# Output-phase normalisation pipelined over two buffers, with the attention-to-output hand-over, prompt steps and last convolution stores reordered

A Trainium2 kernel in raw Bass, reviewed for correctness before it was run.

## The reference

~~~python
import math
import jax, jax.numpy as jnp
from jax import lax
import numpy as np
D_MODEL = 1024
BATCH = 1
SEQ = 128
DEPTH = 1
DEC_BATCH = 1
DEC_SEQ = 2048
PAST_LEN = 128
GRID_W = 64
D_MIX = D_MODEL
D_ATT = D_MIX // 2
D_CONV = D_MIX - D_ATT
HEAD_DIM = 64
V_DIM = 2 * HEAD_DIM
N_ATT_HEADS = D_ATT // V_DIM
CONV_W = 3
ROPE_FREQS = HEAD_DIM // 4
ROPE_BASE = 10000.0
Q_BLOCK = 128
EPS = 1e-6
SPLITS = (D_ATT, D_ATT, D_ATT, D_ATT, D_CONV, D_CONV, D_CONV, D_CONV)
D_IN = sum(SPLITS)
kernel_name = "hymba_diffattn_shortconv_dit_step"
def _rms(x, w):
    xf = x.astype(jnp.float32)
    y = xf * lax.rsqrt(jnp.mean(xf * xf, axis=-1, keepdims=True) + EPS)
    return (y * w.astype(jnp.float32)).astype(x.dtype)
def _modulation(cvec, w_ada, b_ada):
    m = jax.nn.silu(cvec) @ w_ada + b_ada
    return jnp.split(m, 3, axis=-1)
def _lambda_init(layer):
    return 0.8 - 0.6 * math.exp(-0.3 * layer)
def _axial_rope_tables(n):
    rows = n // GRID_W
    t = jnp.arange(rows * GRID_W)
    row = (t // GRID_W).astype(jnp.float32)
    col = (t % GRID_W).astype(jnp.float32)
    inv = 1.0 / (ROPE_BASE ** (jnp.arange(ROPE_FREQS, dtype=jnp.float32) / ROPE_FREQS))
    ang_r = row[:, None] * inv
    ang_c = col[:, None] * inv
    shp = (1, n, 1, 1, ROPE_FREQS)
    return (jnp.cos(ang_r).reshape(shp), jnp.sin(ang_r).reshape(shp),
            jnp.cos(ang_c).reshape(shp), jnp.sin(ang_c).reshape(shp))
def _rope_half(x, cos, sin):
    x1, x2 = jnp.split(x, 2, axis=-1)
    cos = cos.astype(x.dtype)
    sin = sin.astype(x.dtype)
    return jnp.concatenate([x1 * cos - x2 * sin, x2 * cos + x1 * sin], axis=-1)
def _apply_axial_rope(x, tables):
    cos_r, sin_r, cos_c, sin_c = tables
    xr, xc = jnp.split(x, 2, axis=-1)
    return jnp.concatenate([_rope_half(xr, cos_r, sin_r), _rope_half(xc, cos_c, sin_c)], axis=-1)
def _diff_attention(q, k, v, lam):
    b, nq = q.shape[0], q.shape[1]
    nblk = nq // Q_BLOCK
    qb = q.reshape(b, nblk, Q_BLOCK, N_ATT_HEADS, 2, HEAD_DIM).swapaxes(0, 1)
    scale = HEAD_DIM ** -0.5
    def one(qblk):
        s = jnp.einsum('bqhmd,bkhmd->bhmqk', qblk, k).astype(jnp.float32) * scale
        p = jax.nn.softmax(s, axis=-1)
        a = p[:, :, 0] - lam * p[:, :, 1]
        return jnp.einsum('bhqk,bkhe->bqhe', a.astype(v.dtype), v)
    out = lax.map(one, qb)
    return out.swapaxes(0, 1).reshape(b, nq, N_ATT_HEADS, V_DIM)
def _short_conv(u, w, b):
    up = jnp.pad(u, ((0, 0), (1, 1), (0, 0)))
    return up[:, :-2] * w[0] + up[:, 1:-1] * w[1] + up[:, 2:] * w[2] + b
def _project(x, shift, scale, norm_w, w_in, q_norm_w, k_norm_w):
    b, n = x.shape[0], x.shape[1]
    h = _rms(x, norm_w) * (1 + scale) + shift
    z = h @ w_in
    idx = list(np.cumsum(SPLITS)[:-1])
    q, k, v, g_att, cb, cc, ch, g_conv = jnp.split(z, idx, axis=-1)
    q = _rms(q.reshape(b, n, N_ATT_HEADS, 2, HEAD_DIM), q_norm_w)
    k = _rms(k.reshape(b, n, N_ATT_HEADS, 2, HEAD_DIM), k_norm_w)
    v = v.reshape(b, n, N_ATT_HEADS, V_DIM)
    return q, k, v, g_att, cb, cc, ch, g_conv
def _finish(x, att, g_att, cb, cc, ch, g_conv, gate, subln_w, conv_w, conv_b, w_out, lam_init):
    b, n = x.shape[0], x.shape[1]
    att = _rms(att, subln_w) * (1.0 - lam_init)
    att = att.reshape(b, n, D_ATT) * jax.nn.silu(g_att)
    conv = cb * _short_conv(cc * ch, conv_w, conv_b) * jax.nn.silu(g_conv)
    y = jnp.concatenate([att, conv], axis=-1) @ w_out
    return x + gate * y
def setup_inputs(seed: int = 0) -> dict:
    key = jax.random.key(seed)
    ks = jax.random.split(key, 20)
    f = jnp.float32
    nrm = lambda k, s, sc: jax.random.normal(k, s, f) * sc
    return {
        "x_prompt": nrm(ks[0], (BATCH, SEQ, D_MODEL), 1.0),
        "x_sample": nrm(ks[1], (DEC_BATCH, DEC_SEQ, D_MODEL), 1.0),
        "cache_k": nrm(ks[2], (DEC_BATCH, DEPTH, PAST_LEN, N_ATT_HEADS, 2, HEAD_DIM), 1.0),
        "cache_v": nrm(ks[3], (DEC_BATCH, DEPTH, PAST_LEN, N_ATT_HEADS, V_DIM), 1.0),
        "c": nrm(ks[4], (DEC_BATCH, D_MODEL), 1.0),
        "c_ctx": nrm(ks[5], (D_MODEL,), 1.0),
        "norm_w": 1.0 + nrm(ks[6], (DEPTH, D_MODEL), 0.02),
        "w_ada": nrm(ks[7], (DEPTH, D_MODEL, 3 * D_MODEL), 0.5 * D_MODEL ** -0.5),
        "b_ada": nrm(ks[8], (DEPTH, 3 * D_MODEL), 0.02),
        "w_in": nrm(ks[9], (DEPTH, D_MODEL, D_IN), D_MODEL ** -0.5),
        "q_norm_w": 1.0 + nrm(ks[10], (DEPTH, HEAD_DIM), 0.02),
        "k_norm_w": 1.0 + nrm(ks[11], (DEPTH, HEAD_DIM), 0.02),
        "lambda_q1": nrm(ks[12], (DEPTH, HEAD_DIM), 0.1),
        "lambda_k1": nrm(ks[13], (DEPTH, HEAD_DIM), 0.1),
        "lambda_q2": nrm(ks[14], (DEPTH, HEAD_DIM), 0.1),
        "lambda_k2": nrm(ks[15], (DEPTH, HEAD_DIM), 0.1),
        "subln_w": 1.0 + nrm(ks[16], (DEPTH, V_DIM), 0.02),
        "conv_w": nrm(ks[17], (DEPTH, CONV_W, D_CONV), CONV_W ** -0.5),
        "conv_b": nrm(ks[18], (DEPTH, D_CONV), 0.02),
        "w_out": nrm(ks[19], (DEPTH, D_MIX, D_MODEL), D_MIX ** -0.5),
    }
def reference(x_prompt, x_sample, cache_k, cache_v, c, c_ctx, norm_w, w_ada, b_ada, w_in,
              q_norm_w, k_norm_w, lambda_q1, lambda_k1, lambda_q2, lambda_k2, subln_w,
              conv_w, conv_b, w_out):
    rope = _axial_rope_tables(x_sample.shape[1])
    xp = x_prompt
    xs = x_sample
    new_k = []
    new_v = []
    for i in range(DEPTH):
        lam_init = _lambda_init(i)
        lam = (jnp.exp(jnp.sum(lambda_q1[i].astype(jnp.float32) * lambda_k1[i].astype(jnp.float32)))
               - jnp.exp(jnp.sum(lambda_q2[i].astype(jnp.float32) * lambda_k2[i].astype(jnp.float32)))
               + lam_init)
        sh_c, sc_c, ga_c = _modulation(c_ctx, w_ada[i], b_ada[i])
        q, k, v, g_att, cb, cc, ch, g_conv = _project(xp, sh_c, sc_c, norm_w[i], w_in[i],
                                                      q_norm_w[i], k_norm_w[i])
        new_k.append(k)
        new_v.append(v)
        att = _diff_attention(q, k, v, lam)
        xp = _finish(xp, att, g_att, cb, cc, ch, g_conv, ga_c, subln_w[i], conv_w[i], conv_b[i],
                     w_out[i], lam_init)
        sh, sc, ga = _modulation(c, w_ada[i], b_ada[i])
        q, k, v, g_att, cb, cc, ch, g_conv = _project(xs, sh[:, None], sc[:, None], norm_w[i],
                                                      w_in[i], q_norm_w[i], k_norm_w[i])
        q = _apply_axial_rope(q, rope)
        k = _apply_axial_rope(k, rope)
        k_all = jnp.concatenate([k, cache_k[:, i].astype(k.dtype)], axis=1)
        v_all = jnp.concatenate([v, cache_v[:, i].astype(v.dtype)], axis=1)
        att = _diff_attention(q, k_all, v_all, lam)
        xs = _finish(xs, att, g_att, cb, cc, ch, g_conv, ga[:, None], subln_w[i], conv_w[i],
                     conv_b[i], w_out[i], lam_init)
    new_cache_k = jnp.stack(new_k, axis=1)
    new_cache_v = jnp.stack(new_v, axis=1)
    return (xp, xs, new_cache_k, new_cache_v)
_drawn_inputs = setup_inputs
def setup_inputs(seed=0):
    import zlib
    import numpy as np
    out = dict(_drawn_inputs(seed))
    spreads = {}
    factors = {'cache_k': 8.0,
     'cache_v': 8.0,
     'norm_w': 2.843,
     'q_norm_w': 8.0,
     'k_norm_w': 2.739,
     'lambda_q1': 8.0,
     'lambda_k1': 4.597,
     'lambda_q2': 64.0,
     'lambda_k2': 8.0,
     'subln_w': 64.0,
     'conv_b': 26.682}
    for name, (base, spread) in spreads.items():
        noise = np.random.default_rng([zlib.crc32(name.encode()), seed]).standard_normal(out[name].shape)
        drawn = base * np.exp(spread * noise) if base else spread * noise
        out[name] = __import__('jax').numpy.asarray(drawn.astype(out[name].dtype))
    for name, factor in factors.items():
        out[name] = (out[name] * factor).astype(out[name].dtype)
    return out
~~~

## The kernel before

This version passed the check below.

Parts that the change does not touch are left out, as marked.

~~~python
import math
from contextlib import ExitStack
import numpy as np
import concourse.bass as bass
from concourse import mybir
F32 = mybir.dt.float32
F32R = mybir.dt.float32r
ALU = mybir.AluOpType
ACT = mybir.ActivationFunctionType
AX = mybir.AxisListType
P = 128
D = 1024
DJ = D // P
SAMPLE, PROMPT, CACHE = 2048, 128, 128
T = SAMPLE + PROMPT
KEYS = SAMPLE + CACHE
KCOLS = KEYS + PROMPT
H = 4
HD = 64
N = 512
TG = T // N
GROUPS = [(g * N, N) for g in range(TG)] + [(SAMPLE, PROMPT)]
NG = len(GROUPS)
XG = 256
XGROUPS = [(g * XG, XG) for g in range(SAMPLE // XG)] + [(SAMPLE, PROMPT)]
KT = KEYS // P
TILES = T // P
EPS = 1e-6
LAM_INIT = 0.8 - 0.6 * math.exp(-0.3 * 0)
BANKS = 5
QK_UNITS = 2 * NG
CV = 5
CV_UNITS = CV * NG
QT = SAMPLE // P
ITS = H * QT // 4
TGROUPS = [(0, 4), (4, 4), (8, 4), (12, 4), (16, 1)]
PIECES = [(0, 1024), (1024, SAMPLE), (SAMPLE, KEYS)]
S_COMB, S_TR, S_PV, S_OUT = 2, 3, 5, 7
NT = H * QT
# ... lines 40 to 43 left out
def hymba_layer(nc, a):
    spill = {}
    for name, shape in (("k", [H, 2, P, KCOLS]), ("q", [H, 2, P, T]), ("v", [H, P, KT + 1, 2, P]),
                        ("ga", [H, P, T]), ("cv", [H, 2, P, T]), ("att", [H, P, T])):
        spill[name] = nc.dram_tensor(f"spill_{name}", shape, F32, kind="Internal").ap()
    ctx = ExitStack()
    with ctx:
        def sb(name, shape, dt=F32, c=ctx):
            return c.enter_context(nc.sbuf_tensor(name, shape, dt))
        def sem(name):
            return ctx.enter_context(nc.semaphore(name))
        ps = ctx.enter_context(nc.psum_tensor("ps", [P, 8, N], F32))
# ... lines 56 to 95 left out
            stp = sb("stp", [P, 4, 2 * H], F32, bctx)
            qp = sb("qp", [P, 2, 2 * H, P], F32R, bctx)
            kp = sb("kp", [P, 2 * H, P], F32R, bctx)
            vp = sb("vp", [P, H, 2, P], F32R, bctx)
            ep = sb("ep", [P, 2 * H * P], F32, bctx)
            ap_ = sb("ap", [P, H * P], F32, bctx)
            atp = sb("atp", [P, 2, H, P], F32R, bctx)
            pro = sb("pro", [P, H * P], F32, bctx)
        with ExitStack() as cctx:
            worw = sb("worw", [P, 2, DJ, P], F32, cctx)
            atr = sb("atr", [P, H, N], F32, cctx)
            sb("pad0", [P, 2 * KEYS - 2 * DJ * P - H * N], F32, cctx)
            wo = sb("wo", [P, DJ, 2, DJ, P], F32R, cctx)
            gar = sb("gar", [P, H, N], F32, cctx)
            yo = sb("yo", [P, 4, N], F32, cctx)
            csq = sb("csq", [P, N], F32, cctx)
            cstd = sb("cstd", [P, N], F32, cctx)
            crs = sb("crs", [P, N], F32, cctx)
            cy = sb("cy", [P, N], F32, cctx)
            sb("pad1", [P, 1376], F32, cctx)
            mix = sb("mix", [P, 2, 2, DJ, N], F32R, cctx)
            xr = sb("xr", [P, 2, DJ, N], F32, cctx)
        xs = scr[:, 0:4096].rearrange("p (b j t) -> p b j t", b=2, j=DJ)
        xsq = scr[:, 4096:6144].rearrange("p (j t) -> p j t", j=DJ)
        xstd, xrstd = scr[:, 6144:6400], scr[:, 6400:6656]
        vraw = scr[:, 4352:4864]
        vhi, vlo = scr[:, 6656:7168], scr[:, 7168:7680]
        cosT, sinT = scr[:, 0:T], scr[:, T:2 * T]
        qsq, qhi, qlo = ([scr[:, 2 * T + (2 * i + b) * N:2 * T + (2 * i + b + 1) * N] for b in range(2)] for i in range(3))
        qrs, qzn, qt1, qt2 = ([qx[:, 2 * i + b] for b in range(2)] for i in range(4))
        sig = scr[:, 0:2 * N].rearrange("p (b n) -> p b n", b=2)
        gs, ccs, cc_, chi, clo = (scr[:, i * N:(i + 1) * N] for i in range(2, 7))
        ub = scr[:, 7 * N:7 * N + SAMPLE + 2]
        up = scr[:, 7 * N + SAMPLE + 2:7 * N + SAMPLE + 2 + PROMPT + 2]
        g0 = 7 * N + SAMPLE + PROMPT + 4
# ... lines 131 to 223 left out
        V_UNITS = TILES
        QK0 = V_UNITS
        CV0 = V_UNITS + H * QK_UNITS
        ALL = CV0 + H * CV_UNITS
        XN = len(XGROUPS)
        CHUNKS = 32
        QKC, CVC = 4, 12
        CV_SLOT = [4, 1, 2, 3, 0]
        CV_RAW = [0, 1, 0, 1, 0]
# ... lines 233 to 242 left out
        def _(sp):
# ... lines 244 to 266 left out
            for hl, src in ((0, vhi), (1, vlo)):
                sp.dma_start(spill["v"][:, :, KT - 1, hl, :].rearrange("h p e -> p h e"),
                             src.rearrange("p (h e) -> p h e", h=H)).then_inc(stored, 16)
            load_ada(3)
            sp.dma_start(xs[:, 1], a["xT"][:, :, XG:2 * XG]).then_inc(s_x[1], 16)
# ... lines 272 to 278 left out
            for g in range(1, XN + 1):
# ... lines 280 to 290 left out
                for t in v_tiles(g):
                    sp.wait_ge(hi_ready, 2 + t + 1)
                    sp.wait_ge(z_used, t + 1)
                    for hl, src in ((0, vhi), (1, vlo)):
                        sp.dma_start(spill["v"][:, :, t if t < TILES - 1 else KT, hl, :].rearrange("h p e -> p h e"),
                                     src.rearrange("p (h e) -> p h e", h=H)).then_inc(stored, 16)
            sp.wait_ge(nv_ready, 1)
            sp.dma_start(a["new_v"], vraw).then_inc(aux_stored, 16)
            for h in range(H):
                for u in range(QK_UNITS):
# ... lines 301 to 304 left out
                    if u == 7:
                        sp.wait_ge(w_lo, 7 + 2 * h)
                        load_w(8 + 2 * h, 0)
                    sp.wait_ge(q_hi, QK_UNITS * h + u + 1)
                    if u == NG - 1:
                        sp.dma_start(a["new_k"][h], qt1[u % 2][:, 0:n]).then_inc(aux_stored, 16)
                    sp.wait_ge(q_lo, QK_UNITS * h + u + 1)
                    dst = spill["k"] if u < NG else spill["q"]
                    col = c0 if u != NG - 1 else KEYS
                    for hl, src in ((0, qhi), (1, qlo)):
                        sp.dma_start(dst[h, hl, :, col:col + n], src[u % 2][:, 0:n]).then_inc(q_stored[u % 2], 16)
            def load_q(t, head, col):
                for ver in range(2):
                    for hl in range(2):
                        half = HD * (hl ^ ver)
                        sp.dma_start(f32(qb[half:half + HD, t, ver]),
                                     spill["q"][head, hl, :, col:col + P].rearrange("(m d) t -> d m t", m=2))\
                            .then_inc(s_q[t], 16)
            def load_k(head):
                for hl in range(2):
                    sp.dma_start(f32(kb[HD * hl:HD * hl + HD, head % 2]),
                                 spill["k"][head, hl, :, 0:KEYS].rearrange("(m d) t -> d m t", m=2)).then_inc(s_k, 16)
            def load_v(head, part):
                j0, j1 = (0, 9) if part == 0 else (9, KT)
                sp.dma_start(f32(vb[:, j0:j1]), spill["v"][head, :, j0:j1]).then_inc(s_v[part], 16)
            def load_prompt():
                for head in range(H):
                    for hl in range(2):
                        for ver in range(2):
                            half = HD * (hl ^ ver)
                            sp.dma_start(f32(qp[half:half + HD, ver, 2 * head:2 * head + 2]),
                                         spill["q"][head, hl, :, SAMPLE:T].rearrange("(m d) t -> d m t", m=2))\
                                .then_inc(s_p, 16)
                        sp.dma_start(f32(kp[HD * hl:HD * hl + HD, 2 * head:2 * head + 2]),
                                     spill["k"][head, hl, :, KEYS:KCOLS].rearrange("(m d) t -> d m t", m=2))\
                            .then_inc(s_p, 16)
                sp.dma_start(f32(vp[:]), spill["v"][:, :, KT].rearrange("h p l e -> p h l e")).then_inc(s_p, 16)
            def start_attention():
                sp.wait_ge(z_mm, ALL)
                sp.wait_ge(stored, 32 * (2 + V_UNITS))
                for i in range(2):
                    sp.wait_ge(q_stored[i], 32 * H * QK_UNITS // 2)
                load_q(0, 0, 0)
                load_k(0)
                for t in range(1, 4):
                    load_q(t, 0, t * P)
                load_v(0, 0)
                load_v(0, 1)
            for f in range(H):
                c = CVC + CV * f
                for tg in range(NG):
                    c0, n = GROUPS[tg]
                    if tg == 0:
                        sp.wait_ge(w_lo, c + 2)
                        load_w(c + 3, 1)
                        sp.wait_ge(w_lo, c + 3)
                        load_w(c + 4, 0)
                        if f + 1 < H:
                            sp.wait_ge(w_lo, c + 5)
                            load_w(c + 5, 0)
                            load_w(c + 6, 1)
                    sp.wait_ge(z_used, CV0 + CV_UNITS * f + CV * tg + 1)
                    sp.dma_start(spill["ga"][f, :, c0:c0 + n], gs[:, 0:n]).then_inc(aux_stored, 16)
                    if f == H - 1 and tg == TG:
                        start_attention()
                    for tc in ([] if tg == 0 else [tg - 1] if tg < TG else [TG - 1, TG]):
                        c0, n = GROUPS[tc]
                        sp.wait_ge(cvc, 4 + 6 * (NG * f + tc) + 6)
                        for hl, src in ((0, chi), (1, clo)):
                            sp.dma_start(spill["cv"][f, hl, :, c0:c0 + n], src[:, 0:n]).then_inc(stored, 16)
                if f + 1 < H:
                    sp.wait_ge(w_lo, c + 6)
                    load_w(c + 7, 0)
            sp.wait_ge(stored, 32 * (2 + V_UNITS + H * NG))
            sp.wait_ge(aux_stored, 16 * (1 + H + H * NG))
            load_prompt()
            def load_wo(n):
                wait(sp, c_wlo, n - 1)
                sp.dma_start(worw[:, n % 2], a["w_out"][n]).then_inc(c_raw[n % 2], 16)
            for it in range(ITS):
                head = it // 4
                for t in range(4):
                    sp.wait_ge(s_pair, 4 * (4 * it + t + 1))
                    if it == 4 * (H - 1) and t == 0:
                        load_wo(0)
                        load_wo(1)
                    if it % 4 == 0 and t == 0 and head + 1 < H:
                        load_k(head + 1)
                    if it % 4 == 0 and head > 0 and t == 3:
# ... lines 394 to 400 left out
            def loads(tg):
                c0, n = GROUPS[tg]
                par = tg % 2
                wait(sp, c_lo, 4 * tg)
                if tg == 0:
                    sp.wait_ge(t_mm, 5 * NT)
                if tg < TG:
                    for i in range(2):
                        sp.wait_ge(att_stored[i], 16 * (ITS - 4 + tg + 1))
                else:
                    sp.wait_ge(aux_stored, 16 * (1 + H + H * NG + 1))
                sp.dma_start(atr[:, :, 0:n], spill["att"][:, :, c0:c0 + n].rearrange("h p t -> p h t")).then_inc(c_at, 16)
                sp.dma_start(gar[:, :, 0:n], spill["ga"][:, :, c0:c0 + n].rearrange("h p t -> p h t")).then_inc(c_at, 16)
                wait(sp, pv_mm, (NT - 2, NT, 0, 0, 0)[tg])
                wait(sp, o_mm, DJ * (tg - 1))
                for hl in range(2):
                    sp.dma_start(f32(mix[:, par, hl, H:DJ, 0:n]),
                                 spill["cv"][:, hl, :, c0:c0 + n].rearrange("f p t -> p f t")).then_inc(c_mix[par], 16)
                wait(sp, o_used, DJ * (tg - 1))
                if tg == 0:
                    sp.wait_ge(pv_mm, NT)
                    sp.wait_ge(aux_stored, 16 * (1 + H + H * NG + 1))
                    for i in range(2):
# ... lines 424 to 438 left out
        def _(pool):
            pool.memset(eps[:], EPS).then_inc(zr_ready, 1)
            pool.memset(lamc[:, 0:1], 1.0).then_inc(p_t1, 1)
            pool.wait_ge(s_rope, 16)
            def qk_unit(h, u, unit=True, lo=True):
                k = QK_UNITS * h + u
                b = u % 2
                if unit:
# ... lines 447 to 453 left out
                    wait(pool, q_lo, k - 1)
                    pool.tensor_tensor(t1, qzn[b][:, 0:n], cosT[:, cols], ALU.mult).then_inc(p_t1, 1)
                    pool.wait_ge(sh_ready, k + 1)
                    pool.tensor_tensor(t2, t2, sinT[:, cols], ALU.mult).then_inc(p_t2, 1)
# ... lines 458 to 507 left out
        def _(pe):
# ... lines 509 to 593 left out
            def prompt_product():
                pe.wait_ge(pr_v, 8)
                for h in range(H):
                    for i, (l, r) in enumerate(((0, 0), (0, 1), (1, 0))):
                        mm = pe.matmul(ps[:, 3, h * P:(h + 1) * P], vp[:, h, l], atp[:, r, h],
                                       start=(i == 0), stop=(i == 2))
                mm.then_inc(pr_mm, 1)
            def transposes(n, t, g):
                j0, cnt = TGROUPS[g]
                if g == 0:
                    pe.wait_ge(a_ready, 2 * (n + 1))
                    pe.wait_ge(a1_ready, n + 1)
                wait(pe, t_lo, 5 * n + g - 1 if g in (2, 3) else 5 * n if g == 4 else 5 * (n - 1) + g + 3)
                for i in range(cnt):
                    mm = pe.transpose(trbank(g)[:, i * P:(i + 1) * P], e0[:, t, (j0 + i) * P:(j0 + i + 1) * P], ident)
                mm.then_inc(t_mm, 1)
            def product(b, half, part):
                js = (range(0, 9), range(9, KT))[half]
                todo = [(j, l, r) for j in js for l, r in ((0, 0), (0, 1), (1, 0))]
# ... lines 613 to 617 left out
                if part == 3:
                    mm.then_inc(pv_mm, 1)
            def scores(it, t, out, m, k0, k1):
                for ver in range(2):
# ... lines 622 to 626 left out
                return mm
            def step(it, t, sc=True, tr=True, tr_last=True, pv=True):
                n = 4 * it + t
                for p in range(4):
# ... lines 631 to 642 left out
                    if pv:
                        half = 1 - t % 2
                        b = 0 if t in (1, 2) else 1
                        if p == 1 - half:
                            pe.wait_ge(s_v[half], 16 * ((it + (2 if t == 0 else 3)) // 4))
                            if half == 0:
                                pe.wait_ge(t_lo, 5 * (n - 4) + 3)
                                wait(pe, att_evac, 2 * it - (2 if t == 1 else 1))
                            else:
                                pe.wait_ge(t_lo, 5 * (n - 4))
# ... lines 653 to 655 left out
                    if sc and p == 1:
                        wait(pe, expc_done, n)
                        wait(pe, t_lo, 5 * (n - S_TR))
                        scores(it, t, ps[:, 4, 0:P], 0, SAMPLE, KEYS)
                        scores(it, t, ps[:, 4, P:2 * P], 1, SAMPLE, KEYS).then_inc(s_ctx, 1)
            pe.wait_ge(z_used, ALL)
            for it in range(2):
                for t in range(4):
                    n = 4 * it + t
                    step(it, t, tr=n >= S_TR, tr_last=n > S_TR, pv=n >= S_PV)
            with pe.Fori(2, ITS) as it:
                for t in range(4):
                    step(it, t)
            prompt_scores()
            for n in range(NT, NT + S_PV):
                step(n // 4, n % 4, sc=False, tr=n < NT + S_TR, tr_last=n <= NT + S_TR)
                if n == NT + 1:
                    prompt_transposes()
                if n == NT + 2:
                    prompt_product()
            def csums(k, n):
                pe.wait_ge(c_sq, k + 1)
                wait(pe, c_std, k - 1)
                pe.matmul(ps[:, 6 + k % 2, 0:n], ones, csq[:, 0:n], start=True, stop=True).then_inc(c_sum, 1)
            for h in range(H):
                csums(h, GROUPS[0][1])
            for tg in range(NG):
                c0, n = GROUPS[tg]
                for o in range(DJ):
                    k = DJ * tg + o
                    if tg == 0:
                        pe.wait_ge(c_wlo, o + 1)
                    if o == 0:
                        pe.wait_ge(c_mix[tg % 2], 32 * (tg // 2 + 1))
                    wait(pe, o_used, k - 3)
                    for half, js in ((0, range(H, DJ)), (1, range(H))):
                        if o == 0 and half == 1:
                            pe.wait_ge(c_lo, H * (tg + 1))
                        for i, (l, r) in enumerate(((0, 0), (0, 1), (1, 0))):
                            for j in js:
                                mm = pe.matmul(ps[:, k % 4, 0:n], wo[:, o, l, j], mix[:, tg % 2, r, j, 0:n],
                                               start=(half == 0 and i == 0 and j == H),
                                               stop=(half == 1 and i == 2 and j == H - 1))
                    mm.then_inc(o_mm, 1)
                    if o % 2 and tg + 1 < NG:
                        csums(H * (tg + 1) + o // 2, GROUPS[tg + 1][1])
        @block.scalar
        def _(act):
            act.wait_ge(s_const, 48)
            act.activation(sc[:].rearrange("p j v -> p (j v)"), c_in, ACT.Silu).then_inc(sc_ready, 1)
            act.wait_ge(lam_ch, 2)
            act.activation(lamt[:, 2:4], lamt[:, 0:2], ACT.Exp).then_inc(lam_e, 1)
            act.wait_ge(s_craw, 16)
            act.activation(r32(vhi), vraw, ACT.Copy).then_inc(hi_ready, 1)
            def w_split(c, buf, slot, ordinal):
                act.wait_ge(s_raw[buf], 16 * (ordinal + 1))
                act.activation(w[:, slot, 0], raw[:, buf], ACT.Copy).then_inc(w_hi, 1)
            def v_hi(t):
                act.wait_ge(z_mm, t + 1)
                act.wait_ge(stored, 32 * (2 + t))
                act.activation(r32(vhi), ps[:, t % BANKS, :], ACT.Copy).then_inc(hi_ready, 1)
            def x_square(g):
                n = XGROUPS[g][1]
                act.wait_ge(s_x[g % 2], 16 * (g // 2 + 1))
                wait(act, sum_mm, g)
                if g == 0:
                    act.wait_ge(lo_ready, 2)
                act.activation(xsq[:, :, 0:n], xs[:, g % 2, :, 0:n], ACT.Square).then_inc(sq_ready, 1)
            def mod_copy(hf):
                act.wait_ge(mod_mm, hf + 1)
                act.activation(modr[0:2, hf * N:(hf + 1) * N], ps[0:2, hf % BANKS, :], ACT.Copy).then_inc(mod_cp, 1)
            act.wait_ge(s_craw, 32)
            act.wait_ge(stored, 32)
            act.activation(r32(vhi), vraw, ACT.Copy).then_inc(hi_ready, 1)
            mod_copy(0)
            x_square(0)
# ... lines 732 to 767 left out
            for t in v_tiles(XN):
                v_hi(t)
            act.wait_ge(stored, 32 * (2 + V_UNITS))
            act.wait_ge(aux_stored, 16)
            def qk_unit(h, u, sq=True, root=True, hi=True):
                k = QK_UNITS * h + u
                b = u % 2
# ... lines 775 to 830 left out
            def prompt_out():
# ... lines 832 to 834 left out
                act.dma_start(spill["att"][:, :, SAMPLE:T].rearrange("h p t -> p h t"),
                              pro[:].rearrange("p (h t) -> p h t", h=H)).then_inc(aux_stored, 16)
            def wo_hi(n):
                act.wait_ge(c_raw[n % 2], 16 * (n // 2 + 1))
                act.activation(wo[:, n, 0], worw[:, n % 2], ACT.Copy).then_inc(c_whi, 1)
            def tr_hi(n, t, g):
                j0, cnt = TGROUPS[g]
# ... lines 842 to 844 left out
                act.activation(at[:, t // 2, 0, j0:j0 + cnt, (t % 2) * P:(t % 2 + 1) * P],
                               trbank(g).rearrange("p (j q) -> p j q", j=cnt), ACT.Copy).then_inc(t_hi, 1)
            def step(it, t, sc=True, scale=True, tr=True, tr_last=True, out=True):
                n = 4 * it + t
                b = t % 2
                for p in range(4):
# ... lines 851 to 875 left out
                    if out and p == 0:
                        pb = 1 if t == 1 else 0
                        pair = 2 * it - (3 if t == 1 else 2)
                        act.wait_ge(pv_mm, n - S_PV)
                        wait(act, att_stored[pb], 16 * (it - (2 if t == 1 else 1)))
                        act.activation(atto[:, pb], ps[:, 7, pb * 2 * P:(pb + 1) * 2 * P], ACT.Copy).then_inc(att_evac, 1)
                        act.wait_ge(att_evac, pair + 1)
                        u = it - (2 if t == 1 else 1)
# ... lines 884 to 891 left out
                    if p == 1 and scale:
                        act.wait_ge(coef_done, n)
                        k0, k1 = PIECES[1]
                        act.activation(e0[:, (t - 1) % 4, k0:k1], e0[:, (t - 1) % 4, k0:k1], ACT.Copy,
                                       scale=stt[:, 1 - b, 7, 1:2]).then_inc(e0_done, 1)
                if sc:
                    act.wait_ge(d_done, n + 1)
                    act.activation(stt[:, b, 3, :], stt[:, b, 2, :], ACT.Exp).then_inc(f_done, 1)
            for it in range(3):
                for t in range(4):
                    n = 4 * it + t
                    step(it, t, scale=n >= 1, tr=n >= S_TR, tr_last=n > S_TR, out=n >= S_OUT and t % 2 == 1)
            with act.Fori(3, ITS) as it:
                for t in range(4):
                    step(it, t, out=t % 2 == 1)
            for n in range(NT, NT + S_OUT - 1):
                step(n // 4, n % 4, sc=False, scale=n == NT, tr=n < NT + S_TR, tr_last=n <= NT + S_TR,
                     out=n % 2 == 1)
                if n == NT:
                    for o in range(3):
                        wo_hi(o)
                    prompt_exp()
                if n == NT + 1:
                    prompt_hi()
                if n == NT + 2:
                    prompt_out()
                    act.wait_ge(a_ready, 2 * NT)
                    act.wait_ge(a1_ready, NT)
                    act.wait_ge(t_mm, 5 * (NT - 1))
                    for o in range(3, DJ):
                        wo_hi(o)
            def norm(tg, h):
                n = GROUPS[tg][1]
                k = H * tg + h
                if h == 0:
                    act.wait_ge(c_at, 32 * (tg + 1))
                wait(act, c_sum, k)
                act.activation(csq[:, 0:n], atr[:, h, 0:n], ACT.Square).then_inc(c_sq, 1)
                act.wait_ge(c_sum, k + 1)
                wait(act, c_rs, k)
                act.activation(cstd[:, 0:n], ps[:, 6 + k % 2, 0:n], ACT.Sqrt, scale=1.0 / P, bias=eps[:])\
                    .then_inc(c_std, 1)
                act.wait_ge(c_y2, k + 1)
                wait(act, o_mm, DJ * (tg - 1))
                act.activation(mix[:, tg % 2, 0, h, 0:n], cy[:, 0:n], ACT.Copy).then_inc(c_hi, 1)
            for tg in range(NG):
                for h in range(H):
                    norm(tg, h)
        @block.vector
        def _(dve):
            dve.wait_ge(s_const, 48)
            for i in range(2):
                dve.tensor_tensor_reduce(lamj[:, i], lamv[:, 2 * i], lamv[:, 2 * i + 1], 1.0, 0.0, ALU.mult, ALU.add,
                                         lamt[:, i:i + 1]).then_inc(lam_ch, 1)
            dve.tensor_scalar(sublns[:], subln, 1.0 - LAM_INIT, None, ALU.mult).then_inc(lam_ch, 1)
            dve.tensor_scalar(qks[:, 0:1], qk_w[:, 0:1], HD ** -0.5, None, ALU.mult).then_inc(lam_ch, 1)
            dve.tensor_copy(qks[:, 1:2], qk_w[:, 1:2]).then_inc(lam_ch, 1)
            dve.wait_ge(lam_e, 1)
            dve.tensor_tensor(lamt[:, 4:5], lamt[:, 3:4], lamt[:, 2:3], ALU.subtract).then_inc(lam_ch, 1)
            dve.wait_ge(lam_ch, 6)
            dve.tensor_scalar(lamc[:, 1:2], lamt[:, 4:5], -LAM_INIT, None, ALU.add).then_inc(lam_ch, 1)
            def cache_lo(i):
                dve.wait_ge(hi_ready, i + 1)
                dve.tensor_tensor(r32(vlo), vraw, vhi, ALU.subtract).then_inc(lo_ready, 1)
            cache_lo(0)
            cache_lo(1)
            def w_split(c, buf, slot):
                dve.wait_ge(w_hi, c + 1)
                dve.tensor_tensor(w[:, slot, 1], raw[:, buf], f32(w[:, slot, 0]), ALU.subtract).then_inc(w_lo, 1)
            def v_lo(t):
                dve.wait_ge(hi_ready, 2 + t + 1)
                dve.tensor_tensor(r32(vlo), ps[:, t % BANKS, :], vhi, ALU.subtract).then_inc(z_used, 1)
            def x_recip(g):
                n = XGROUPS[g][1]
                dve.wait_ge(std_ready, g + 1)
                wait(dve, xn_ready, g)
                dve.reciprocal(xrstd[:, 0:n], xstd[:, 0:n]).then_inc(rstd_ready, 1)
            dve.wait_ge(s_x[0], 16)
            x_recip(0)
            for g in range(XN):
# ... lines 972 to 975 left out
                dve.tensor_tensor(x, x, xrstd[:, 0:n].rearrange("p (o t) -> p o t", o=1).to_broadcast([P, DJ, n]),
                                  ALU.mult).then_inc(xn_ready, 1)
                for t in tiles[:-1]:
                    v_lo(t)
                if g == 0:
# ... lines 981 to 984 left out
                    dve.wait_ge(mod_ch, 1)
                    dve.tensor_scalar(mult[:], mod[:, 8:16], 1.0, None, ALU.add).then_inc(mod_ch, 1)
                    dve.wait_ge(mod_ch, 2)
                    dve.tensor_tensor(mult[:], mult[:], norm_w.rearrange("p (n o) -> p n o", o=1).to_broadcast([P, DJ, 2]),
                                      ALU.mult).then_inc(mod_ch, 1)
                    for c in range(4):
                        w_split(c, c % 2, c)
# ... lines 992 to 1003 left out
            v_lo(TILES - 2)
            dve.wait_ge(z_mm, TILES)
            dve.wait_ge(hi_ready, 2 + TILES)
            dve.wait_ge(sum_mm, XN)
# ... lines 1008 to 1103 left out
            def prompt_maps():
# ... lines 1105 to 1111 left out
                dve.wait_ge(pr_v, 3)
                dve.reciprocal(stp[:, 2], stp[:, 1]).then_inc(pr_v, 1)
                dve.wait_ge(pr_v, 4)
                dve.tensor_tensor(stp[:, 3].rearrange("p (h m) -> p h m", m=2),
# ... lines 1116 to 1118 left out
                dve.wait_ge(pr_v, 5)
                dve.tensor_tensor(maps(ep[:]), maps(ep[:]), wide(stp[:, 3]), ALU.mult).then_inc(pr_v, 1)
                dve.wait_ge(pr_v, 6)
                eh = ep[:].rearrange("p (h m t) -> p h m t", h=H, m=2)
                dve.tensor_tensor(ap_[:].rearrange("p (h t) -> p h t", h=H), eh[:, :, 0], eh[:, :, 1], ALU.add)\
                    .then_inc(pr_v, 1)
            def prompt_lo():
                dve.wait_ge(pr_a, 2)
                dve.tensor_tensor(atp[:, 1].rearrange("p h t -> p (h t)"), ps[:, 2, :],
                                  f32(atp[:, 0]).rearrange("p h t -> p (h t)"), ALU.subtract).then_inc(pr_v, 1)
            def wo_lo(n):
                dve.wait_ge(c_whi, n + 1)
                dve.tensor_tensor(wo[:, n, 1], worw[:, n % 2], f32(wo[:, n, 0]), ALU.subtract).then_inc(c_wlo, 1)
            def tr_lo(n, t, g):
                j0, cnt = TGROUPS[g]
                dve.wait_ge(t_hi, 5 * n + g + 1)
                cols = slice((t % 2) * P, (t % 2 + 1) * P)
                dve.tensor_tensor(at[:, t // 2, 1, j0:j0 + cnt, cols], trbank(g).rearrange("p (j q) -> p j q", j=cnt),
                                  f32(at[:, t // 2, 0, j0:j0 + cnt, cols]), ALU.subtract).then_inc(t_lo, 1)
            def combine(n, t, c):
                k0, k1 = PIECES[c]
                dve.wait_ge(e1_done, 3 * n + (1 if c == 0 else 2))
                dve.scalar_tensor_tensor(e0[:, t, k0:k1], e0[:, t, k0:k1], stt[:, t % 2, 7, c:c + 1],
                                         e1[:, t % 2, k0:k1], ALU.mult, ALU.add).then_inc(a_ready, 1)
            def step(it, t, sc=True, den=True, comb=True, tr=True, tr_last=True):
                n = 4 * it + t
                b = t % 2
                for p in range(4):
                    m, c = p // 2, p % 2
                    if sc:
# ... lines 1149 to 1151 left out
                        dve.tensor_reduce(stt[:, b, 0, 3 * m + c:3 * m + c + 1],
                                          ps[:, 2 * c:2 * c + 2, :].rearrange("p c n -> p (c n)"), AX.X, ALU.max,
                                          negate=True).then_inc(mx_done, 1)
                    if p == 0 and tr_last:
                        tr_lo(n - 1 - S_TR, (t - 1 - S_TR) % 4, 3)
                    if p == 0 and den:
# ... lines 1158 to 1160 left out
                        dve.wait_ge(den_done, n)
                        dve.reciprocal(stt[:, 1 - b, 6, 0:2], stt[:, 1 - b, 5, 0:2]).then_inc(rden_done, 1)
                    if p > 0 and tr:
                        tr_lo(n - S_TR, (t - S_TR) % 4, p - 1)
# ... lines 1165 to 1170 left out
                        combine(n - S_COMB, (t - S_COMB) % 4, p)
                    if p == 0 and tr_last:
                        tr_lo(n - 1 - S_TR, (t - 1 - S_TR) % 4, 4)
                    if sc and p == 2:
                        dve.wait_ge(s_ctx, n + 1)
                        dve.tensor_reduce(stt[:, b, 0, 2:6:3], ps[:, 4, 0:2 * P].rearrange("p (m k) -> p m k", m=2), AX.X,
                                          ALU.max, negate=True).then_inc(mxc_done, 1)
            for t in range(4):
                step(0, t, den=t >= 1, comb=t >= S_COMB, tr=t >= S_TR, tr_last=t > S_TR)
            with dve.Fori(1, ITS) as it:
                for t in range(4):
                    step(it, t)
            for n in range(NT, NT + S_TR + 1):
                step(n // 4, n % 4, sc=False, den=n == NT, comb=n < NT + S_COMB, tr=n < NT + S_TR)
                if n == NT:
                    for o in range(3):
                        wo_lo(o)
                    prompt_maps()
                if n == NT + 2:
                    prompt_lo()
                    for o in range(3, DJ):
                        wo_lo(o)
            def norm(tg, h):
                n = GROUPS[tg][1]
                k = H * tg + h
                dve.wait_ge(c_std, k + 1)
                dve.reciprocal(crs[:, 0:n], cstd[:, 0:n]).then_inc(c_rs, 1)
                dve.wait_ge(c_rs, k + 1)
                dve.scalar_tensor_tensor(cy[:, 0:n], atr[:, h, 0:n], sublns[:], crs[:, 0:n], ALU.mult, ALU.mult)\
                    .then_inc(c_y1, 1)
                dve.wait_ge(c_y1, k + 1)
                dve.tensor_tensor(cy[:, 0:n], cy[:, 0:n], gar[:, h, 0:n], ALU.mult).then_inc(c_y2, 1)
                dve.wait_ge(c_hi, k + 1)
                dve.tensor_tensor(mix[:, tg % 2, 1, h, 0:n], cy[:, 0:n], f32(mix[:, tg % 2, 0, h, 0:n]), ALU.subtract)\
                    .then_inc(c_lo, 1)
            dve.wait_ge(c_at, 32)
            for h in range(H):
                norm(0, h)
            for tg in range(NG):
                c0, n = GROUPS[tg]
                v = 0 if tg < TG else 1
                for o in range(DJ):
                    k = DJ * tg + o
                    dve.wait_ge(o_mm, k + 1)
                    if o == 0:
                        dve.wait_ge(c_x[tg % 2], 16 * (tg // 2 + 1))
                    wait(dve, o_st[o % 4], 16 * (2 * tg + o // 4))
                    dve.scalar_tensor_tensor(yo[:, o % 4, 0:n], ps[:, k % 4, 0:n], mod[:, 16 + o, v:v + 1],
                                             xr[:, tg % 2, o, 0:n], ALU.mult, ALU.add).then_inc(o_used, 1)
                    if o % 2 and tg + 1 < NG:
                        if o == 1:
                            dve.wait_ge(c_at, 32 * (tg + 2))
                        norm(tg + 1, o // 2)
def _rope_tables():
    grid_w, freqs, base = 64, HD // 4, 10000.0
    t = np.arange(SAMPLE)
    inv = (np.float32(1.0) / (np.float32(base) ** (np.arange(freqs, dtype=np.float32) / np.float32(freqs))))
    inv = inv.astype(np.float32)
    ang = np.stack([(t // grid_w).astype(np.float32)[:, None] * inv, (t % grid_w).astype(np.float32)[:, None] * inv])
    cos, sin = np.cos(ang).astype(np.float32), np.sin(ang).astype(np.float32)
    table = np.zeros((P, 2, T), np.float32)
    table[:, 0, SAMPLE:] = 1.0
    for p in range(P):
        d = p % HD
        half, lower, i = d // 32, d % 32 < 16, d % 16
        table[p, 0, :SAMPLE] = cos[half, :, i]
        table[p, 1, :SAMPLE] = -sin[half, :, i] if lower else sin[half, :, i]
    return table.reshape(P, 2 * T)
# ... lines 1239 to 1242 left out
def kernel(**inputs):
# ... lines 1244 to 1257 left out
    small = np.concatenate([
        cols(x["norm_w"][0]), np.tile(x["q_norm_w"][0], 2)[:, None], np.tile(x["k_norm_w"][0], 2)[:, None],
# ... lines 1260 to 1279 left out
    aps = {k[3:]: nc.dram_tensor(k, v.shape, mybir.dt.from_np(v.dtype), kind="ExternalInput").ap()
           for k, v in arrays.items()}
    for name, shape in (("y", [DJ, P, T]), ("new_k", [H, P, PROMPT]), ("new_v", [P, H * P])):
        aps[name] = nc.dram_tensor(f"out_{name}", shape, F32, kind="ExternalOutput").ap()
# ... lines 1284 to 1291 left out
~~~

## The change

The change shortens the tail of the layer. The per-head normalisation before the output projection is split into square, root and high-part stages on the Scalar engine, with `csq`, `crs` and `cy` doubled and the reciprocal done in place, so that successive heads overlap. The Tensor engine starts the convolution half of the first four output blocks between the column sums. The prompt products and `w_out` splits move to later drain steps, and the last two convolution stores go between the first attention loads so that they do not queue behind all of them.

~~~diff
--- before.py
+++ after.py
@@ -107,13 +107,12 @@
             sb("pad0", [P, 2 * KEYS - 2 * DJ * P - H * N], F32, cctx)
             wo = sb("wo", [P, DJ, 2, DJ, P], F32R, cctx)
             gar = sb("gar", [P, H, N], F32, cctx)
             yo = sb("yo", [P, 4, N], F32, cctx)
-            csq = sb("csq", [P, N], F32, cctx)
-            cstd = sb("cstd", [P, N], F32, cctx)
-            crs = sb("crs", [P, N], F32, cctx)
-            cy = sb("cy", [P, N], F32, cctx)
-            sb("pad1", [P, 1376], F32, cctx)
+            csq = sb("csq", [P, 2, N], F32, cctx)
+            crs = sb("crs", [P, 2, N], F32, cctx)
+            cy = sb("cy", [P, 2, N], F32, cctx)
+            sb("pad1", [P, 352], F32, cctx)
             mix = sb("mix", [P, 2, 2, DJ, N], F32R, cctx)
             xr = sb("xr", [P, 2, DJ, N], F32, cctx)
         xs = scr[:, 0:4096].rearrange("p (b j t) -> p b j t", b=2, j=DJ)
         xsq = scr[:, 4096:6144].rearrange("p (j t) -> p j t", j=DJ)
@@ -338,19 +337,13 @@
                         sp.dma_start(f32(kp[HD * hl:HD * hl + HD, 2 * head:2 * head + 2]),
                                      spill["k"][head, hl, :, KEYS:KCOLS].rearrange("(m d) t -> d m t", m=2))\
                             .then_inc(s_p, 16)
                 sp.dma_start(f32(vp[:]), spill["v"][:, :, KT].rearrange("h p l e -> p h l e")).then_inc(s_p, 16)
-            def start_attention():
-                sp.wait_ge(z_mm, ALL)
-                sp.wait_ge(stored, 32 * (2 + V_UNITS))
-                for i in range(2):
-                    sp.wait_ge(q_stored[i], 32 * H * QK_UNITS // 2)
-                load_q(0, 0, 0)
-                load_k(0)
-                for t in range(1, 4):
-                    load_q(t, 0, t * P)
-                load_v(0, 0)
-                load_v(0, 1)
+            def store_conv(f, tc):
+                c0, n = GROUPS[tc]
+                sp.wait_ge(cvc, 4 + 6 * (NG * f + tc) + 6)
+                for hl, src in ((0, chi), (1, clo)):
+                    sp.dma_start(spill["cv"][f, hl, :, c0:c0 + n], src[:, 0:n]).then_inc(stored, 16)
             for f in range(H):
                 c = CVC + CV * f
                 for tg in range(NG):
                     c0, n = GROUPS[tg]
@@ -364,18 +357,26 @@
                             load_w(c + 5, 0)
                             load_w(c + 6, 1)
                     sp.wait_ge(z_used, CV0 + CV_UNITS * f + CV * tg + 1)
                     sp.dma_start(spill["ga"][f, :, c0:c0 + n], gs[:, 0:n]).then_inc(aux_stored, 16)
-                    if f == H - 1 and tg == TG:
-                        start_attention()
-                    for tc in ([] if tg == 0 else [tg - 1] if tg < TG else [TG - 1, TG]):
-                        c0, n = GROUPS[tc]
-                        sp.wait_ge(cvc, 4 + 6 * (NG * f + tc) + 6)
-                        for hl, src in ((0, chi), (1, clo)):
-                            sp.dma_start(spill["cv"][f, hl, :, c0:c0 + n], src[:, 0:n]).then_inc(stored, 16)
+                    for tc in ([] if tg == 0 else [tg - 1] if tg < TG else [TG - 1, TG] if f < H - 1 else []):
+                        store_conv(f, tc)
                 if f + 1 < H:
                     sp.wait_ge(w_lo, c + 6)
                     load_w(c + 7, 0)
+            sp.wait_ge(z_mm, ALL)
+            sp.wait_ge(stored, 32 * (2 + V_UNITS))
+            for i in range(2):
+                sp.wait_ge(q_stored[i], 32 * H * QK_UNITS // 2)
+            load_q(0, 0, 0)
+            load_k(0)
+            store_conv(H - 1, TG - 1)
+            load_q(1, 0, P)
+            load_q(2, 0, 2 * P)
+            store_conv(H - 1, TG)
+            load_q(3, 0, 3 * P)
+            load_v(0, 0)
+            load_v(0, 1)
             sp.wait_ge(stored, 32 * (2 + V_UNITS + H * NG))
             sp.wait_ge(aux_stored, 16 * (1 + H + H * NG))
             load_prompt()
             def load_wo(n):
@@ -668,37 +669,44 @@
                     step(it, t)
             prompt_scores()
             for n in range(NT, NT + S_PV):
                 step(n // 4, n % 4, sc=False, tr=n < NT + S_TR, tr_last=n <= NT + S_TR)
-                if n == NT + 1:
+                if n == NT + 2:
                     prompt_transposes()
-                if n == NT + 2:
+                if n == NT + 4:
                     prompt_product()
             def csums(k, n):
                 pe.wait_ge(c_sq, k + 1)
                 wait(pe, c_std, k - 1)
-                pe.matmul(ps[:, 6 + k % 2, 0:n], ones, csq[:, 0:n], start=True, stop=True).then_inc(c_sum, 1)
-            for h in range(H):
-                csums(h, GROUPS[0][1])
-            for tg in range(NG):
-                c0, n = GROUPS[tg]
-                for o in range(DJ):
-                    k = DJ * tg + o
+                pe.matmul(ps[:, 6 + k % 2, 0:n], ones, csq[:, k % 2, 0:n], start=True, stop=True).then_inc(c_sum, 1)
+            def out_half(tg, o, half):
+                n = GROUPS[tg][1]
+                k = DJ * tg + o
+                if half == 0:
                     if tg == 0:
                         pe.wait_ge(c_wlo, o + 1)
                     if o == 0:
                         pe.wait_ge(c_mix[tg % 2], 32 * (tg // 2 + 1))
                     wait(pe, o_used, k - 3)
-                    for half, js in ((0, range(H, DJ)), (1, range(H))):
-                        if o == 0 and half == 1:
-                            pe.wait_ge(c_lo, H * (tg + 1))
-                        for i, (l, r) in enumerate(((0, 0), (0, 1), (1, 0))):
-                            for j in js:
-                                mm = pe.matmul(ps[:, k % 4, 0:n], wo[:, o, l, j], mix[:, tg % 2, r, j, 0:n],
-                                               start=(half == 0 and i == 0 and j == H),
-                                               stop=(half == 1 and i == 2 and j == H - 1))
+                elif o == 0:
+                    pe.wait_ge(c_lo, H * (tg + 1))
+                js = range(H) if half else range(H, DJ)
+                for i, (l, r) in enumerate(((0, 0), (0, 1), (1, 0))):
+                    for j in js:
+                        mm = pe.matmul(ps[:, k % 4, 0:n], wo[:, o, l, j], mix[:, tg % 2, r, j, 0:n],
+                                       start=(half == 0 and i == 0 and j == H),
+                                       stop=(half == 1 and i == 2 and j == H - 1))
+                if half:
                     mm.then_inc(o_mm, 1)
-                    if o % 2 and tg + 1 < NG:
+            for h in range(H):
+                csums(h, GROUPS[0][1])
+                out_half(0, h, 0)
+            for tg in range(NG):
+                for o in range(DJ):
+                    if tg > 0 or o >= H:
+                        out_half(tg, o, 0)
+                    out_half(tg, o, 1)
+                    if o % 2 == 0 and tg + 1 < NG:
                         csums(H * (tg + 1) + o // 2, GROUPS[tg + 1][1])
         @block.scalar
         def _(act):
             act.wait_ge(s_const, 48)
@@ -907,37 +915,50 @@
             for n in range(NT, NT + S_OUT - 1):
                 step(n // 4, n % 4, sc=False, scale=n == NT, tr=n < NT + S_TR, tr_last=n <= NT + S_TR,
                      out=n % 2 == 1)
                 if n == NT:
-                    for o in range(3):
-                        wo_hi(o)
+                    wo_hi(0)
+                    wo_hi(1)
                     prompt_exp()
-                if n == NT + 1:
-                    prompt_hi()
                 if n == NT + 2:
-                    prompt_out()
                     act.wait_ge(a_ready, 2 * NT)
                     act.wait_ge(a1_ready, NT)
+                    wo_hi(2)
+                    wo_hi(3)
+                if n == NT + 3:
+                    prompt_hi()
                     act.wait_ge(t_mm, 5 * (NT - 1))
-                    for o in range(3, DJ):
+                    for o in range(4, DJ):
                         wo_hi(o)
-            def norm(tg, h):
+            prompt_out()
+            def square(tg, h):
                 n = GROUPS[tg][1]
                 k = H * tg + h
                 if h == 0:
                     act.wait_ge(c_at, 32 * (tg + 1))
-                wait(act, c_sum, k)
-                act.activation(csq[:, 0:n], atr[:, h, 0:n], ACT.Square).then_inc(c_sq, 1)
+                wait(act, c_sum, k - 1)
+                act.activation(csq[:, k % 2, 0:n], atr[:, h, 0:n], ACT.Square).then_inc(c_sq, 1)
+            def root(tg, h):
+                n = GROUPS[tg][1]
+                k = H * tg + h
                 act.wait_ge(c_sum, k + 1)
-                wait(act, c_rs, k)
-                act.activation(cstd[:, 0:n], ps[:, 6 + k % 2, 0:n], ACT.Sqrt, scale=1.0 / P, bias=eps[:])\
+                wait(act, c_y1, k - 1)
+                act.activation(crs[:, k % 2, 0:n], ps[:, 6 + k % 2, 0:n], ACT.Sqrt, scale=1.0 / P, bias=eps[:])\
                     .then_inc(c_std, 1)
+            def mix_hi(tg, h):
+                n = GROUPS[tg][1]
+                k = H * tg + h
                 act.wait_ge(c_y2, k + 1)
                 wait(act, o_mm, DJ * (tg - 1))
-                act.activation(mix[:, tg % 2, 0, h, 0:n], cy[:, 0:n], ACT.Copy).then_inc(c_hi, 1)
+                act.activation(mix[:, tg % 2, 0, h, 0:n], cy[:, k % 2, 0:n], ACT.Copy).then_inc(c_hi, 1)
             for tg in range(NG):
-                for h in range(H):
-                    norm(tg, h)
+                for h in range(H + 2):
+                    if h < H:
+                        square(tg, h)
+                    if 1 <= h <= H:
+                        root(tg, h - 1)
+                    if h >= 2:
+                        mix_hi(tg, h - 2)
         @block.vector
         def _(dve):
             dve.wait_ge(s_const, 48)
             for i in range(2):
@@ -1182,31 +1203,41 @@
                     step(it, t)
             for n in range(NT, NT + S_TR + 1):
                 step(n // 4, n % 4, sc=False, den=n == NT, comb=n < NT + S_COMB, tr=n < NT + S_TR)
                 if n == NT:
-                    for o in range(3):
-                        wo_lo(o)
+                    wo_lo(0)
+                    wo_lo(1)
                     prompt_maps()
                 if n == NT + 2:
+                    wo_lo(2)
+                    wo_lo(3)
+                if n == NT + 3:
                     prompt_lo()
-                    for o in range(3, DJ):
+                    for o in range(4, DJ):
                         wo_lo(o)
             def norm(tg, h):
                 n = GROUPS[tg][1]
                 k = H * tg + h
+                rs, y = crs[:, k % 2, 0:n], cy[:, k % 2, 0:n]
+                if h == 0:
+                    dve.wait_ge(c_at, 32 * (tg + 1))
                 dve.wait_ge(c_std, k + 1)
-                dve.reciprocal(crs[:, 0:n], cstd[:, 0:n]).then_inc(c_rs, 1)
+                dve.reciprocal(rs, rs).then_inc(c_rs, 1)
                 dve.wait_ge(c_rs, k + 1)
-                dve.scalar_tensor_tensor(cy[:, 0:n], atr[:, h, 0:n], sublns[:], crs[:, 0:n], ALU.mult, ALU.mult)\
-                    .then_inc(c_y1, 1)
+                dve.scalar_tensor_tensor(y, atr[:, h, 0:n], sublns[:], rs, ALU.mult, ALU.mult).then_inc(c_y1, 1)
+                if h > 0:
+                    mix_lo(tg, h - 1)
                 dve.wait_ge(c_y1, k + 1)
-                dve.tensor_tensor(cy[:, 0:n], cy[:, 0:n], gar[:, h, 0:n], ALU.mult).then_inc(c_y2, 1)
+                dve.tensor_tensor(y, y, gar[:, h, 0:n], ALU.mult).then_inc(c_y2, 1)
+            def mix_lo(tg, h):
+                n = GROUPS[tg][1]
+                k = H * tg + h
                 dve.wait_ge(c_hi, k + 1)
-                dve.tensor_tensor(mix[:, tg % 2, 1, h, 0:n], cy[:, 0:n], f32(mix[:, tg % 2, 0, h, 0:n]), ALU.subtract)\
-                    .then_inc(c_lo, 1)
-            dve.wait_ge(c_at, 32)
+                dve.tensor_tensor(mix[:, tg % 2, 1, h, 0:n], cy[:, k % 2, 0:n], f32(mix[:, tg % 2, 0, h, 0:n]),
+                                  ALU.subtract).then_inc(c_lo, 1)
             for h in range(H):
                 norm(0, h)
+            mix_lo(0, H - 1)
             for tg in range(NG):
                 c0, n = GROUPS[tg]
                 v = 0 if tg < TG else 1
                 for o in range(DJ):
@@ -1216,12 +1247,13 @@
                         dve.wait_ge(c_x[tg % 2], 16 * (tg // 2 + 1))
                     wait(dve, o_st[o % 4], 16 * (2 * tg + o // 4))
                     dve.scalar_tensor_tensor(yo[:, o % 4, 0:n], ps[:, k % 4, 0:n], mod[:, 16 + o, v:v + 1],
                                              xr[:, tg % 2, o, 0:n], ALU.mult, ALU.add).then_inc(o_used, 1)
-                    if o % 2 and tg + 1 < NG:
-                        if o == 1:
-                            dve.wait_ge(c_at, 32 * (tg + 2))
-                        norm(tg + 1, o // 2)
+                    if tg + 1 < NG:
+                        if o % 2 == 0:
+                            norm(tg + 1, o // 2)
+                        elif o == DJ - 1:
+                            mix_lo(tg + 1, H - 1)
 def _rope_tables():
     grid_w, freqs, base = 64, HD // 4, 10000.0
     t = np.arange(SAMPLE)
     inv = (np.float32(1.0) / (np.float32(base) ** (np.arange(freqs, dtype=np.float32) / np.float32(freqs))))
~~~

## The check

The check is the build for the chip, then a run in the instruction-level simulator with its race detector on. The run must end, and the outputs must be finite and agree with the reference within bounds. The ways it can end:

A. it passes
B. a data race: two accesses to the same memory (SBUF, PSUM or DRAM) that nothing orders, a PSUM bank conflict among them
C. a semaphore race: a wait that different increments can meet, or an increment or clear that is not ordered with a wait and can change what the wait sees
D. deadlock or hang: instructions wait on each other for ever, whether the build finds the cycle, the simulator stops, or the run times out
E. NaN or inf turns up in an output or on the way
F. wrong values: finite, but they differ from the reference by more than the check allows
G. a read of memory that was never written or still holds another tile's data, or an access out of bounds
H. the build refuses the kernel: no space, an operand or instruction that the hardware rules do not allow, or a check of the builder such as low-precision accumulation
I. the chip stops the program with an error

## The review, before the run

**SBUF overlay.** The old buffers took 4·512 + 1376 = 3424 floats. The new ones take 3·1024 + 352 = 3424, so `mix` and `xr` keep their addresses. `cy` now covers former padding, which by the sizes lies over `vb`. The Scalar engine waits `pv_mm` ≥ NT at step NT+5 before any `square`, and the Vector engine's `cy` write follows through `c_std`. No attention product can still be reading there.

**Two-buffer reuse, k = H·tg+h.**
- `csq[k%2]`: `wait(act, c_sum, k - 1)` covers csums k-2.
- `crs[k%2]`: `wait(act, c_y1, k - 1)` covers the last read, y1 of k-2. The in-place reciprocal is fenced by `c_std` and `c_rs`.
- PSUM banks 6 and 7: `wait(pe, c_std, k - 1)` covers root k-2.
- `cy[k%2]`: `mix_lo(k-2)` runs on the same engine before reciprocal k, and y1 of k waits for that reciprocal through `c_rs`, which covers both. It waited `c_hi` ≥ k-1, so `mix_hi(k-2)` has finished too. At group boundaries `mix_lo(tg, H-1)` runs before the next group's norms.
- `atr` and `gar` have one buffer; `wait(sp, c_lo, 4 * tg)` follows every read of the previous group.
- `mix`: `mix_hi` keeps `o_mm` ≥ DJ·(tg-1), and `mix_lo` follows through `c_hi`.

**Deadlock in the norm pipeline.** For group tg+1 with K = 4(tg+1), the Tensor engine issues csums K..K+3 after o = 0, 2, 4, 6. Root K needs only csums K. `mix_hi` K comes after root K+1, which needs the csums after o = 2. The Vector engine asks for `c_hi` K+1 only inside norm 1, after `yo` 2. The last `mix_lo` is at o = 7, before the Tensor engine's `c_lo` wait in the next group. Blocks o need `o_used` ≥ k-3, which is always already reachable. In the first group, csums 3 needs square 3, which follows `mix_hi` 0; that needs only `c_y2` ≥ 1. The chain closes.

**Early output halves.** `out_half(0, h, 0)` opens banks 0–3. Bank 3 was read by `prompt_out`, which precedes square 0 on the Scalar engine, and csums(0) waits `c_sq`. Bank 2 was read by `prompt_lo`, covered by `pr_v` ≥ 8 in `prompt_product`. The sums use banks 6 and 7, so by the Trainium skill's PSUM page their start flag clears no bits in banks 0–3. `start` stays on half 0, and `stop` with `o_mm` on half 1. `c_wlo` and `c_mix` are waited in half 0.

**Drain steps.**
- Tensor: transposes at NT+2, product at NT+4, the last index of its range.
- Scalar: `prompt_hi` at NT+3, `prompt_out` after NT+5.
- Vector: `prompt_lo` at NT+3, its last step.
- The product at NT+3 needs `att_evac` 31, which Scalar step NT+3 gives after `pv_mm` ≥ NT-2, reached at Tensor step NT+2.
- `wo_hi` and `wo_lo` still run 0..7 in order. `load_wo(n)` needs `c_wlo` ≥ n-1, always satisfied by earlier splits.
- `wo[3]` no longer follows the explicit `t_mm` wait. It still follows `a_ready` and `a1_ready`, and the Scalar engine's tr_hi calls in step NT+2 depend on nearly all transposes by then.

**SP stores.** Group indices match the old order: groups 3 and 4 of the last f are simply taken out of the loop. `stored` still ends at 32·(2+17+20). Only `load_q(1)` to `load_q(3)` and `load_v` now come after convolution work. That work precedes attention in the Scalar and Vector programs shown. `chi` and `clo` were already live beside the attention loads before.

**Numerics.** The operations and values are unchanged; only buffers and order move.

**Least trusted.** The hidden SP loop around `loads(tg)`. The Vector engine now waits `c_at` for tg+1 after `yo` 0 instead of `yo` 1. If SP issued `loads(tg+1)` only after storing block 1, this would hang. The `atr` and `gar` loads wait only on `c_lo` and attention stores, and prefetching at the group's start is the natural form. The hidden Pool code is the other unread part.

Chances: A 0.87, B 0.04, C 0.01, D 0.05, E 0.003, F 0.015, G 0.005, H 0.005, I 0.002.

Forecast: A

## The result

The version passed the check.

## Why

The version passed, so the build and the simulator with its race detector found no fault. What follows explains this from the printed lines. The slips described are not run.

**Addresses.** The replaced buffers and the new ones each sum to 3424 floats: 4·512 + 1376 against 3·1024 + 352. `mix` and `xr` therefore stay where they were. The new `cy` lies wholly in the former `pad1`. Whatever attention buffer lies beneath is free by then if it feeds the products: the Scalar engine's `act.wait_ge(pv_mm, n - S_PV)` at n = NT+5 waits for NT, and every `square` comes later.

**Two buffers per head.** With k = H·tg+h, each slot was last used by k-2.
- `wait(act, c_sum, k - 1)` covers `csq`.
- `wait(act, c_y1, k - 1)` covers `crs`.
- `wait(pe, c_std, k - 1)` covers banks 6 and 7.

The Scalar engine's own order repeats this cover. `mix_hi(k-2)`, which needs `c_y2`, comes before root k, and root k-2 comes before square k.

The doubling is what makes the k-1 thresholds and the new order right:
- With one `crs`, root k could overwrite what y1 of k-1 still reads, because within a group `mix_hi(k-1)` comes after root k.
- With one `cy`, y1 of k would, for h > 0, overwrite the slot before `mix_lo(k-1)` reads it. In `norm`, y1 stands ahead of `mix_lo(tg, h - 1)`.

**Same-engine reads.** The Trainium skill's page "VectorE: DVE Perf Modes" says a Vector instruction that reads what the one just before wrote can read stale data, and that a semaphore between them removes this. The in-place reciprocal has `dve.wait_ge(c_rs, k + 1)`, and y1 to y2 has `dve.wait_ge(c_y1, k + 1)`. `mix_lo` reads y2's result after `c_hi`, whose `mix_hi` waited for `c_y2`.

**Count of `c_lo`.** Heads 0 to 2 are split inside norms 1 to 3. Head 3 is split by `mix_lo(0, H - 1)` at the start, and by the `elif o == DJ - 1` branch afterwards. That gives four per group, which `pe.wait_ge(c_lo, H * (tg + 1))` needs. Without that branch the Tensor engine would wait for ever.

**Early output halves.** `out_half(0, h, 0)` runs for four blocks, and `ps[:, k % 4]` gives four banks. For k ≤ 3, `o_used` need not exceed 0. A fifth early block would wait for `o_used` ≥ 1. The Vector engine would be waiting for `o_mm` ≥ 1, which only a later second half gives, so both would stop.

The `c_mix` wait now stands before csums 1. For tg = 0 its loads, by the waits printed in `loads`, depend on `t_mm`, `att_stored` and `pv_mm`, and not on any norm, so those waits close no cycle.

**Drain steps.** `prompt_product` after NT+4 is in the last trip of `range(NT, NT + S_PV)`. `prompt_lo` at NT+3 is in the Vector loop's last trip. One step later, either would never be emitted.

Tensor step NT+3 needs `att_evac` 31. Scalar step NT+3 gives it before `prompt_hi`, and the `pv_mm` it waits for there is NT-2, from Tensor step NT+2.

**SP stores.** The last f takes groups 0 to 2 in the loop and 3 and 4 after it, so `stored` still reaches 32·39. Attention on the Tensor engine starts behind `pe.wait_ge(z_used, ALL)`, and the new `cvc` waits concern earlier convolution work.

**Not settled.** The Pool code, the SP store loop and the attention buffers' declarations are partly left out. No run removes one wait at a time, so which of the doubled guards are needed is open. No timing is shown.

## On a chip

No run on a chip is shown. The Trainium skill's page "ScalarE: Activation LUTs" says the chip's `Sqrt` comes from a table that is not exact in fp32 and has a loose error budget, so the margin of the normalisation on a chip is open, though the previous version used the same function. Whether the new overlap saves time is open, since nothing shown measures it.

## The review in hindsight

The forecast was right. The deciding step was the pair of checks on the norm pipeline. The first found the last user of each doubled slot. The second walked csums, root, `mix_hi` and `mix_lo` through one group until "The chain closes." The review also recounted the overlay and the `stored` total with real numbers, which closed two simple ways to break this change.

Two points were thinner than they read. "`c_wlo` and `c_mix` are waited in half 0" records the waits but does not ask whether they can block. The `c_mix` wait now stands ahead of csums 1, so it could have joined a cycle. The printed waits of `loads` show no such cycle, because for tg = 0 they need nothing from a norm.

The statement that the former padding "by the sizes lies over `vb`" rests on declarations that are left out. The argument through `pv_mm` holds if what lies there is used only as an input of the attention products.

The place named least trusted, the SP loop around `loads(tg)`, could not be closed from the printed code. The pass shows that the earlier `c_at` wait does not hang.

## What to carry to other kernels

When a buffer is doubled so that stages overlap, find the last reader of each slot again and recompute every threshold from it. A merge such as an in-place reciprocal can change which instruction that reader is. Where the last item of a pipeline is finished outside the loop body, count the increments per group against the consumer's wait. Where work is started early, count how many banks it may hold open before the first wait that only later work can satisfy.
